# A change to a kernel

A Trainium2 kernel in raw Bass. Each change is traced through the code before it is run; then its result is given, and at the end why.

## The inputs

From the reference program:

~~~python
D_MODEL = 1024
BATCH = 1
SEQ = 512
DEPTH = 2
CHUNK = 64
D_MIX = D_MODEL
CONV_CH = D_MIX // 4
CONV_WIDTH = 31
HEAD_DIM = 64
N_Q_HEADS = (D_MIX // 2) // HEAD_DIM
N_KV_HEADS = 2
Q_PER_KV = N_Q_HEADS // N_KV_HEADS
ATTN_WIDTH = N_Q_HEADS * HEAD_DIM
KV_WIDTH = N_KV_HEADS * HEAD_DIM
WINDOW = 128
WINDOW_CHUNKS = WINDOW // CHUNK
ROPE_THETA = 500000.0
ROPE_DIM = HEAD_DIM // 4
GMLP_WIDTH = D_MIX // 4
GMLP_HEADS = 4
GMLP_HEAD_DIM = GMLP_WIDTH // GMLP_HEADS
GMLP_BLOCK = 128
OFF_CONV = 0
OFF_Q = OFF_CONV + 2 * CONV_CH
OFF_K = OFF_Q + ATTN_WIDTH
OFF_V = OFF_K + KV_WIDTH
OFF_GMLP = OFF_V + KV_WIDTH
D_IN = OFF_GMLP + 2 * GMLP_WIDTH
N_EXPERTS = 16
N_GROUPS = 4
EXPERTS_PER_GROUP = N_EXPERTS // N_GROUPS
TOP_K = 2
D_EXPERT = D_MODEL // 2
LN_EPS = 1e-5
DN_ALPHA = (2 * DEPTH) ** 0.25
DN_BETA = (8 * DEPTH) ** -0.25
kernel_name = 'hybrid_conv_swa_gmlp_moe_block'
_drawn_inputs = setup_inputs
def setup_inputs(seed: int = 0) -> dict:
    key = jax.random.key(seed)
    ks = jax.random.split(key, 24)
    f32 = jnp.float32
    def nrm(k, shape, scale):
        return jax.random.normal(k, shape, f32) * scale
    return {
        'x': nrm(ks[0], (BATCH, SEQ, D_MODEL), 1.0),
        'w_in': nrm(ks[1], (DEPTH, D_MODEL, D_IN), D_MODEL ** -0.5),
        'b_in': nrm(ks[2], (DEPTH, D_IN), 0.02),
        'conv_w': nrm(ks[3], (DEPTH, CONV_WIDTH, CONV_CH), CONV_WIDTH ** -0.5),
        'conv_b': nrm(ks[4], (DEPTH, CONV_CH), 0.02),
        'conv_ln_g': 1.0 + nrm(ks[5], (DEPTH, CONV_CH), 0.02),
        'conv_ln_b': nrm(ks[6], (DEPTH, CONV_CH), 0.02),
        'attn_sinks': nrm(ks[7], (DEPTH, N_Q_HEADS), 0.5),
        'gmlp_ln_g': 1.0 + nrm(ks[8], (DEPTH, GMLP_WIDTH), 0.02),
        'gmlp_ln_b': nrm(ks[9], (DEPTH, GMLP_WIDTH), 0.02),
        'gmlp_w_s': nrm(ks[10], (DEPTH, GMLP_HEADS, GMLP_BLOCK, GMLP_BLOCK), GMLP_BLOCK ** -0.5),
        'gmlp_b_s': 1.0 + nrm(ks[11], (DEPTH, GMLP_HEADS, GMLP_BLOCK), 0.02),
        'w_out': nrm(ks[12], (DEPTH, D_MIX, D_MODEL), (D_MIX ** -0.5) * DN_BETA),
        'b_out': nrm(ks[13], (DEPTH, D_MODEL), 0.02),
        'ln_mix_g': 1.0 + nrm(ks[14], (DEPTH, D_MODEL), 0.02),
        'ln_mix_b': nrm(ks[15], (DEPTH, D_MODEL), 0.02),
        'w_router': nrm(ks[16], (D_MODEL, N_EXPERTS), D_MODEL ** -0.5),
        'router_bias': nrm(ks[17], (N_EXPERTS,), 0.01),
        'exp_w_gate': nrm(ks[18], (DEPTH, N_EXPERTS, D_MODEL, D_EXPERT), D_MODEL ** -0.5),
        'exp_w_up': nrm(ks[19], (DEPTH, N_EXPERTS, D_MODEL, D_EXPERT), D_MODEL ** -0.5),
        'exp_w_down': nrm(ks[20], (DEPTH, N_EXPERTS, D_EXPERT, D_MODEL), (D_EXPERT ** -0.5) * DN_BETA),
        'ln_ffn_g': 1.0 + nrm(ks[21], (DEPTH, D_MODEL), 0.02),
        'ln_ffn_b': nrm(ks[22], (DEPTH, D_MODEL), 0.02),
    }
def setup_inputs(seed=0):
    import zlib
    import numpy as np
    out = dict(_drawn_inputs(seed))
    spreads = {}
    factors = {'conv_b': 3.059,
     'conv_ln_g': 4.06,
     'conv_ln_b': 5.261,
     'attn_sinks': 29.626,
     'gmlp_ln_g': 5.831,
     'gmlp_ln_b': 7.469,
     'gmlp_b_s': 5.387}
    for name, (base, spread) in spreads.items():
        noise = np.random.default_rng([zlib.crc32(name.encode()), seed]).standard_normal(out[name].shape)
        drawn = base * np.exp(spread * noise) if base else spread * noise
        out[name] = __import__('jax').numpy.asarray(drawn.astype(out[name].dtype))
    for name, factor in factors.items():
        out[name] = (out[name] * factor).astype(out[name].dtype)
    return out
~~~

## The kernel

This version passes the check below. Parts that the changes do not touch are left out, as marked.

~~~python
from contextlib import ExitStack
import numpy as np
import concourse.bass as bass
from concourse import mybir
F32 = mybir.dt.float32
BF16 = mybir.dt.bfloat16
I32 = mybir.dt.int32
F32R = mybir.dt.float32r
ALU = mybir.AluOpType
ACT = mybir.ActivationFunctionType
AX = mybir.AxisListType
P = 128
D = 1024
KD = D // P
T = 512
TT = T // P
DEPTH = 2
# ... lines 18 to 27 left out
E = 16
# ... lines 29 to 33 left out
ALPHA = (2 * DEPTH) ** 0.25
PIECE = 256
NPIECE = D_IN // PIECE
MAXCH = 64
CH = 64
# ... lines 39 to 42 left out
K_ID, K_IOTA, K_SUM, K_KG, K_TOK, K_OFF, K_LAST = 0, 128, 256, 272, 276, 284, 285
NCONST = 289
# ... lines 45 to 52 left out
def build(nc, a):
    ctx = ExitStack()
    with ctx:
# ... lines 56 to 63 left out
        slot.append([sb(f"w_{n}2", [P, 4096]) for n in ("gate", "up", "down")])
        wh = [shared(f"wh{i}", pieces_at + 16384 * i, 2048, F32R) for i in range(SLOTS)]
        wl = [shared(f"wl{i}", pieces_at + 16384 * i + 8192, 2048, F32R) for i in range(SLOTS)]
        xT_at = nc.sbuf_base
        moex = sb("moex", [P, KD * T])
        xTh = shared("xTh", xT_at, KD * T, F32R)
        low_at = nc.sbuf_base
        moew = sb("moew", [P, KD * T])
        xTl = shared("xTl", low_at, KD * T, F32R)
        xtok = sb("xtok", [P, TT, D])
# ... lines 74 to 80 stand in the diff
        silu = moemem[0:64, 2048:2560]
        he = moex[:, 1792:2048]
        qr = slot[0][0][:, 0:2048].rearrange("p (m t) -> p m t", m=4)
        gv = slot[0][0][:, 2048:3072].rearrange("p (j c) -> p j c", j=TT)
        kr = slot[0][0][:, 3072:3584]
        rows3 = slot[0][0][:, 0:3072].rearrange("p (r n) -> p r n", r=3)
# ... lines 87 to 90 left out
        ycomb = [slot[1][1][:, D * j:D * j + D] for j in range(TT)]
# ... lines 92 to 108 left out
        cst = sb("cst", [P, NCONST])
        col = sb("col", [P, NCOL])
        wr = moemem[:, 2048:2048 + KD * E].rearrange("p (k e) -> p k e", k=KD)
        ident = cst[:, K_ID:K_ID + P]
# ... lines 113 to 116 left out
        small = sb("small", [P, 160])
        startf = sb("startf", [P, DEPTH, E + 1])
        starti = sb("starti", [P, DEPTH * (E + 1)], I32)
        toki = sb("toki", [P, MAXCH], I32)
        gatef = sb("gatef", [P, MAXCH])
        gather_idx = sb("gather_idx", [P, 1], I32)
        scatter_idx = sb("scatter_idx", [P, 1], I32)
        idle = sb("idle", [P, 2])
        eps = small[:, 0:1]
        mhalf = small[:, 1:5]
        bn6 = small[:, 8:20]
        mv = small[:, 20:28]
# ... lines 129 to 136 stand in the diff
        lg, ex, sel, lose, key, oh1, oh2, kk = (
            scr[:, 64 * i:64 * i + 64].rearrange("p (j e) -> p j e", j=TT) for i in range(8))
        oh12 = scr[:, 320:448].rearrange("p (r n) -> p r n", r=2)
        pr = scr[:, 512:608].rearrange("p (g m) -> p g m", m=6)
        gsc, gkey, ing = (scr[:, 608 + 16 * i:624 + 16 * i].rearrange("p (j g) -> p j g", j=TT) for i in range(3))
        r4 = [scr[:, 656 + 4 * i:660 + 4 * i] for i in range(6)]
# ... lines 143 to 163 left out
        bank = [ctx.enter_context(nc.psum_tensor(f"bank{i}", [P, 512], F32)) for i in range(8)]
        x1d = [nc.dram_tensor(f"x1_rows{l}", [T, D], F32, kind="Internal").ap() for l in range(DEPTH)]
        yd = [nc.dram_tensor(f"y_rows{l}", [T, D], F32, kind="Internal").ap() for l in range(DEPTH)]
# ... lines 167 to 205 left out
        idx_set, gathered, first_in, dst_set, scattered = (
            sem(n) for n in ("idx_set", "gathered", "first_in", "dst_set", "scattered"))
        gather_sent, scatter_sent = sem("gather_sent"), sem("scatter_sent")
        xg_moved, xg_turned, xgT_set = sem("xg_moved"), sem("xg_turned"), sem("xgT_set")
        wide_half, wide_first, wide_done, narrow_done = sem("wide_half"), sem("wide_first"), sem("wide_done"), sem("narrow_done")
        silu_set, he_set, he_turned, heT_set, y_set = (
            sem(n) for n in ("silu_set", "he_set", "he_turned", "heT_set", "y_set"))
        y_in = [sem(f"y_in{i}") for i in range(TT)]
        row_set = [sem(f"row_set{j}") for j in range(TT)]
        zero_set, y_zeroed, x1_in = sem("zero_set"), sem("y_zeroed"), sem("x1_in")
        last_set, y_added = sem("last_set"), sem("y_added")
# ... lines 217 to 225 left out
        def first_chunk(eng, l, e):
            return eng.value_load(starti[0:1, bass.ds(l * (E + 1) + e, 1)], min_val=l * E + e,
                                  max_val=(l + 1) * (MAXCH // DEPTH - 1) - (E - e))
        def turned(q, j, i):
            return bank[2 * j + i] if q % 2 else bank[4 * i + j]
        def shifted(l, ffn):
            return (0, 2) if ffn and l + 1 < DEPTH else (0, 1, 2)
# ... lines 233 to 240 left out
        def _(sp):
# ... lines 242 to 268 left out
            def load_rows(l):
                sp.wait_ge(wide_done, first_chunk(sp, l, E - 2) * 2)
                for j in range(TT):
                    sp.dma_start(ycomb[j], x1d[l][P * j:P * j + P, :]).then_inc(x1_in, 16)
            def zero_choices():
                sp.wait_ge(zero_set, 1)
                for l in range(DEPTH):
                    for j in range(TT):
                        sp.dma_start(yd[l][P * j:P * j + P, :], moemem[:, 0:D]).then_inc(y_zeroed, 16)
            for l in range(DEPTH):
                if l == 0:
# ... lines 280 to 285 left out
                    sp.sem_inc(wraw_in[0], 16)
                    sp.dma_start(col[:, :], a["cols"][l]).then_inc(col_in, 16)
                    load_piece(l, 1)
                    sp.dma_start(cst[:, :], a["const"]).then_inc(const_in, 16)
# ... lines 290 to 334 left out
                starts = [first_chunk(sp, l, e) for e in range(1, E - 1)]
# ... lines 336 to 341 left out
                if l + 1 == DEPTH:
                    load_rows(l)
            for j in range(TT):
                sp.wait_ge(row_set[j], DEPTH)
# ... lines 346 to 348 left out
        def _(pe):
# ... lines 350 to 353 left out
            def project(l):
# ... lines 355 to 419 left out
                scores(l, 0)
# ... lines 421 to 423 left out
                scores(l, 1)
                turn_probs(l, 0)
# ... lines 426 to 429 left out
                scores(l, 2)
            def turn_values(l):
# ... lines 432 to 435 left out
                for j in range(TT):
                    mm = pe.transpose(bank[6][:, P * j:P * j + P], vT[:, P * j:P * j + P], ident)
                mm.then_inc(v_turned, 1)
            def turn_gates(l):
                pe.wait_ge(proj_act, l * len(PROJ_ACT) + PROJ_ACT.index(11) + 1)
                for j in range(TT):
                    for m in range(2):
                        mm = pe.transpose(bank[2 + j // 2][:, GM * (j % 2) + P * m:GM * (j % 2) + P * m + P],
                                          gvT[:, m, P * j:P * j + P], ident)
# ... lines 445 to 464 left out
            def scores(l, b):
                n = TT * l + b
                if b == 0:
                    pe.wait_ge(rot_used, 5 * (l + 1))
                    pe.wait_ge(mask_set, l + 1)
                else:
                    pe.wait_ge(p_done, n)
                for m in range(4):
                    for c in (2 * b, 2 * b + 1):
                        for g in range(2):
                            o, h = (64, 64) if c == 0 else (0, P)
                            mm = pe.matmul(bank[4 + g][64 * (c % 2):64 * (c % 2) + 64, P * m + o:P * m + P],
                                           qr[64 * g:64 * g + 64, m, 64 * c:64 * c + 64],
                                           kr[64 * g:64 * g + 64, 64 * c + 64 - h:64 * c + 64], start=True, stop=True)
                            if m == 3:
                                mm.then_inc(s_done, 1)
            def turn_probs(l, b):
                n = TT * l + b
                pe.wait_ge(pn_done, n + 1)
                if b == 0:
                    pe.wait_ge(v_set, l + 1)
                    pe.wait_ge(cen_set, 2 * (l + 1))
                else:
                    pe.wait_ge(pt_act, n)
                    pe.wait_ge(pt_dve, n)
                if b == 1:
                    pe.wait_ge(conv_norm, 2 * (l + 1))
                for h in range(NQ):
                    mm = pe.transpose(bank[6 + h // 4][:, P * (h % 4):P * (h % 4) + P], Pm[b % 2][:, h, :], ident)
                mm.then_inc(pt_done, 1)
            def attend(l, b):
                n = TT * l + b
                pe.wait_ge(pt_act, n + 1)
                pe.wait_ge(pt_dve, n + 1)
                if b > 0:
                    pe.wait_ge(o_low, n)
                else:
                    pe.wait_ge(voff_in, 32 * (l + 1))
                    pe.wait_ge(gvh_set, l + 1)
                for c in range(2):
                    for g in range(2):
                        mm = pe.matmul(bank[3][64 * g:64 * g + 64, 256 * c:256 * c + 256],
                                       vmem[:, 1 - c, b, 64 * g:64 * g + 64],
                                       PT[:, 4 * g:4 * g + 4, 64 * c:64 * c + 64], start=True, stop=True)
                mm.then_inc(o_done, 1)
            def spatial(l, m):
                pe.wait_ge(gvn_set, l + 1)
                pe.wait_ge(gm_in, 96 * (l + 1))
                pe.wait_ge(ws_zeroed, l + 1)
                if m == 1:
                    pe.wait_ge(gm_raw, 2 * l + 1)
                for j in range(TT):
                    for g in range(2):
                        h = 2 * m + g
                        mm = pe.matmul(bank[2][64 * g:64 * g + 64, P * j:P * j + P], gv[:, j, 64 * h:64 * h + 64],
                                       wsT[:, h, :], start=True, stop=True)
                mm.then_inc(gm_done, 1)
# ... lines 522 to 535 left out
            def out_first(l, j):
                if j == 0:
                    pe.wait_ge(proj_act, len(PROJ_ACT) * (l + 1))
                    pe.wait_ge(conv_low, 2 * (l + 1))
                if j == 2:
                    pe.wait_ge(gm_raw, 2 * (l + 1))
                pe.wait_ge(o_low, TT * l + j + 1)
                mm = out_rows(l, 0, j, 0, 6)
                if j == TT - 1:
                    mm.then_inc(op_quarter, 1)
            def out_second(l):
                pe.wait_ge(gm_low, 2 * (l + 1))
                for j in range(TT):
                    out_rows(l, 0, j, 6, KD).then_inc(op_half, 1)
                for j in range(TT):
                    out_rows(l, 1, j, 0, KD).then_inc(op_done, 1)
                    if j >= 2:
                        turn(2 * l, j - 2)
            def turn(q, j):
                if q % 2:
                    pe.wait_ge(row_set[j], q // 2 + 1)
                else:
                    pe.wait_ge(ln_out, TT * (q // 2) + j + 1)
                for k in range(KD):
                    mm = pe.transpose(turned(q, j, k // 4)[:, P * (k % 4):P * (k % 4) + P],
                                      xtok[:, j, P * k:P * k + P], ident)
                mm.then_inc(tr_done, 1)
            def logits_high(l, j):
                if j == 0:
                    pe.wait_ge(tr_low, 2 * (TT * 2 * l + 1))
                elif j == 1:
                    pe.wait_ge(tr_high, 2 * (TT * 2 * l + 2))
                else:
                    pe.wait_ge(tr_low, 2 * (TT * 2 * l + 2))
                    pe.wait_ge(tr_high, 2 * (TT * 2 * l + j + 1))
                pe.wait_ge(wr_low, 1)
                for k in range(KD):
                    pe.matmul(bank[score_bank(j)][0:2 * E, 0:P], wrs[:, k, :], xparts[0][:, k, P * j:P * j + P],
                              start=(k == 0), stop=False)
            def logits_low(l, j):
                pe.wait_ge(tr_low, 2 * (TT * 2 * l + j + 1))
                for k in range(KD):
                    mm = pe.matmul(bank[score_bank(j)][0:E, 0:P], wrp[0][:, k, :], xparts[1][:, k, P * j:P * j + P],
                                   start=False, stop=(k == KD - 1))
                mm.then_inc(lgT_done, 1)
            def turn_scores(l):
                for j in range(TT):
                    pe.wait_ge(lgT_set, TT * l + j + 1)
                    mm = pe.matmul(bank[2][:, E * j:E * j + E], lgT[:, P * j:P * j + P],
                                   cst[0:2 * E, K_SUM:K_SUM + E], start=True, stop=True)
                mm.then_inc(lg_done, 1)
            def route(l):
                idle_products(24)
                pe.wait_ge(rt_sel, l + 1)
                for j in range(TT + 1):
                    own = j < TT
                    for i in range(j):
                        mm = pe.matmul(bank[2][:, E * j:E * j + E], onesb[:, :], selb[:, i, :],
                                       start=(i == 0), stop=(not own and i == j - 1))
                    if own:
                        pe.matmul(bank[2][:, E * j:E * j + E], utri[:, :], selb[:, j, :], start=(j == 0), stop=True)
                mm.then_inc(rk_done, 1)
                pe.wait_ge(first_hot, l + 1)
                for j in range(TT):
                    mm = pe.matmul(bank[1][:, 0:2], hot_first[:, j, :, :], tok_r[:, 2 * j:2 * j + 2],
                                   start=(j == 0), stop=(j == TT - 1))
                mm.then_inc(first_done, 1)
                idle_products(16)
                pe.wait_ge(start_set, l + 1)
                starts = [first_chunk(pe, l, e) for e in range(6)]
                for q in range(2 * TT):
                    if q % TT == 0:
                        pe.wait_ge(rt_hot, 2 * l + q // TT + 1)
                    mm = pe.matmul(bank[3][:, 0:MAXCH], hot_slot[:, q, :, :], hot_rows[:, q, :],
                                   start=(q == 0), stop=(q == 2 * TT - 1))
                mm.then_inc(tab_done, 1)
                starts += [first_chunk(pe, l, e) for e in range(6, 12)]
                return starts
            def late_tables(l):
                pe.wait_ge(rt_late, l + 1)
                for q in range(2 * TT):
                    mm = pe.matmul(bank[6][:, 0:2 * MAXCH], hot_slot[:, q, :, :], hot_gate[:, q, :],
                                   start=(q == 0), stop=(q == 2 * TT - 1))
                mm.then_inc(late_done, 1)
            def idle_products(n):
                for _ in range(n):
                    pe.matmul(bank[7][:, 0:256], wrs[:, 0:4, :], wrs[:, :, :], start=True, stop=True)
            def turn_gathered(l):
                for i in range(4):
                    mm = pe.transpose(bank[4][:, P * i:P * i + P], xg[:, P * i:P * i + P], ident)
                mm.then_inc(xg_turned, 1)
            def turn_hidden(c, i):
                pe.wait_ge(he_set, c * 4 + 2 * (i + 1))
                pe.transpose(bank[2 + i][:, 0:P], he[:, P * i:P * i + P], ident).then_inc(he_turned, 1)
            def widen(e, k, i):
                w = weights(e, k // 4)[:, k % 4, :]
                x = xgT[:, k % 4, k // 4, :]
                return [pe.matmul(bank[i][CH * n:CH * n + CH, 0:256], x, w[:, 512 * n + 256 * i:512 * n + 256 * i + 256],
                                  start=(k == 0), stop=(k == KD - 1)) for n in range(2)]
            def narrow(e, k):
                wd = weights(e, DOWN)
                return [pe.matmul(bank[5][CH * n:CH * n + CH, :], heT[:, k, :], wd[:, k, 512 * n:512 * n + 512],
                                  start=(k == 0), stop=(k == KF - 1)) for n in range(2)]
            def chunk(l, e, c):
                weights_in(pe, l, e, HIGH_K)
                pe.wait_ge(xgT_set, c + (l + 1))
                for k in range(4):
                    for i in range(2):
                        mms = widen(e, k, i)
                for mm in mms:
                    mm.then_inc(wide_half, 1)
                weights_in(pe, l, e, LOW_K)
                for i, done in ((0, wide_first), (1, wide_done)):
                    for k in range(4, KD):
                        mms = widen(e, k, i)
                    for mm in mms:
                        mm.then_inc(done, 1)
                turn_hidden(c, 0)
                pe.wait_ge(xg_moved, c * 2 + 2)
                turn_gathered(l)
                weights_in(pe, l, e, DOWN)
                pe.wait_ge(y_set, c + 1)
                pe.wait_ge(heT_set, c * 2 + 1)
                narrow(e, 0)
                turn_hidden(c, 1)
                narrow(e, 1)
                pe.wait_ge(heT_set, c * 2 + 2)
                narrow(e, 2)
                for mm in narrow(e, 3):
                    mm.then_inc(narrow_done, 1)
            def add_choices(l, end):
                def whole(j, h):
                    if h == 0:
                        pe.wait_ge(y_in[j], 16 * (l + 1))
# ... lines 670 to 730 stand in the diff
                return col[:, C_BIN + i:C_BIN + i + 1]
            def tile(l, t):
                act.wait_ge(proj_done, PROJ * l + t + 1)
                return bank[t if t < 4 else t % 2][:, :]
            def piece(l, q):
                n = PIECES * l + q
# ... lines 737 to 742 left out
            def project(l):
                if l == 0:
# ... lines 745 to 751 left out
                    act.sem_inc(piece_high, 1)
# ... lines 753 to 756 left out
                for m in range(2):
# ... lines 758 to 762 left out
                    act.sem_inc(proj_act, 1)
# ... lines 764 to 850 left out
            def gathered_turned(c, l):
                act.wait_ge(xg_turned, c + (l + 1))
                act.activation(xgT, bank[4][:, :].rearrange("p (i h s) -> p i h s", i=4, h=2), ACT.Copy)\
                   .then_inc(xgT_set, 1)
            def gate_silu(c, i):
                act.wait_ge((wide_first, wide_done)[i], c * 2 + 2)
                act.activation(silu[:, 256 * i:256 * i + 256], bank[i][CH:P, 0:256], ACT.Silu).then_inc(silu_set, 1)
            def result(c, b):
                act.wait_ge(narrow_done, c * 2 + 2)
                act.activation(ysb[b], bank[5][:, :], ACT.Copy, scale=gatef[:, bass.ds(c, 1)]).then_inc(y_set, 1)
            def chunk(l, c, last):
                gate_silu(c, 0)
                gate_silu(c, 1)
                gathered_turned(c + 1, l)
                act.wait_ge(late_set, l + 1)
                if last and l + 1 < DEPTH:
                    act.wait_ge(narrow_done, first_chunk(act, l, E - 1) * 2)
                    piece(l + 1, 0)
                    piece(l + 1, 1)
                if not last:
                    act.wait_ge(scattered, (c + 2) * 16)
                result(c, 1 if last else 0)
            act.sem_inc(y_set, 1)
            act.sem_inc(silu_set, 2)
            for l in range(DEPTH):
                project(l)
# ... lines 877 to 903 left out
                first, end = first_chunk(act, l, 0), first_chunk(act, l, E)
                gathered_turned(first, l)
                with act.Fori(first, end - 1) as c:
                    chunk(l, c, False)
                chunk(l, end - 1, True)
                if l + 1 < DEPTH:
# ... lines 910 to 920 left out
        def _(dve):
            chain = [0]
            def link(x):
                chain[0] += 1
                x.then_inc(dve_chain, 1)
                dve.wait_ge(dve_chain, chain[0])
# ... lines 927 to 932 left out
            def rope(l, n, x):
                dve.wait_ge(rot_done, 5 * l + n + 1)
                dve.wait_ge(mixc_in, 16 * (l + 1))
                link(dve.tensor_tensor(tmp[:, 0:T], bank[4 + n % 2][:, :], sinT, ALU.mult))
                link(dve.tensor_tensor(x, x, cosT, ALU.mult))
                link(dve.tensor_tensor(x, x, tmp[:, 0:T], ALU.add))
                dve.sem_inc(rot_used, 1)
            def gate_conv(l, m):
                dve.wait_ge(proj_done, PROJ * l + 2 * m + 2)
                dve.wait_ge(sig_set, 2 * l + m + 1)
                link(dve.scalar_tensor_tensor(glu[:, m, TAPS - 1:], bank[2 * m + 1][:, :],
                                              col[:, C_BIN + 2 * m + 1:C_BIN + 2 * m + 2], u[:, m, :], ALU.add, ALU.mult))
                dve.sem_inc(proj_dve, 1)
                dve.sem_inc(glu_read, 1)
            def taps(m, lo, hi):
                w = C_CW + TAPS * m
                acc = [bank[6 - 4 * m][:, :], bank[7 - 4 * m][:, :]]
                for k in range(lo, hi):
                    x, wk, o = glu[:, m, k:k + T], col[:, w + k:w + k + 1], acc[k % 2]
                    if k == 0:
                        y = dve.tensor_scalar(o, x, wk, col[:, C_CB + m:C_CB + m + 1], ALU.mult, ALU.add)
                    elif k == 1:
                        y = dve.tensor_scalar(o, x, wk, None, ALU.mult)
                    else:
                        y = dve.scalar_tensor_tensor(o, x, wk, o, ALU.mult, ALU.add)
# ... lines 958 to 960 left out
                if hi == TAPS:
                    dve.wait_ge(dve_chain, chain[0])
                    dve.sem_inc(odd_taps, 1)
            def join_taps(l, m):
                dve.wait_ge(odd_copied, 2 * l + m + 1)
                dve.tensor_tensor(cv[:, m, :], bank[6 - 4 * m][:, :], cv[:, m, :], ALU.add).then_inc(conv_acc, 1)
            def softmax_max(l, b):
# ... lines 968 to 973 left out
                link(dve.scalar_tensor_tensor(smax[i], smax[i], HD ** -0.5, col[:, C_SINK:C_SINK + NQ],
                                              ALU.mult, ALU.max))
                dve.tensor_scalar(snmax[i], smax[i], -1.0, None, ALU.mult)
                link(dve.tensor_tensor(ses[i], col[:, C_SINK:C_SINK + NQ], smax[i], ALU.subtract))
                dve.sem_inc(s_max, 1)
            def softmax_norm(l, b):
# ... lines 980 to 982 left out
                link(dve.tensor_tensor(ssum[i], ssum[i], ses[i], ALU.add))
                link(dve.reciprocal(ssum[i], ssum[i]))
                dve.tensor_tensor(Pm[i], Pm[i], ssum[i].unsqueeze(2).broadcast_to([P, NQ, P]), ALU.mult).then_inc(pn_done, 1)
# ... lines 986 to 991 left out
            def gmlp(l, m):
                dve.wait_ge(gm_done, 2 * l + m + 1)
                bc = bsp[:, m, :].unsqueeze(1).broadcast_to([P, TT, P])
                ps = bank[2][:, :].rearrange("p (j i) -> p j i", j=TT)
                link(dve.tensor_tensor(gmr[:, m, :].rearrange("p (j i) -> p j i", j=TT), ps, bc, ALU.add))
                dve.tensor_tensor(gmr[:, m, :], gmr[:, m, :], u[:, m, :], ALU.mult).then_inc(gm_raw, 1)
# ... lines 998 to 1017 left out
            def norm_in(l, j, ffn):
                q = 2 * l + ffn
                if ffn:
                    dve.wait_ge(y_added, 2 * (TT * l + j + 1))
# ... lines 1022 to 1026 left out
                link(dve.tensor_scalar(ve[:, j:j + 1], mv[:, 2 * j + 1:2 * j + 2],
                                       EPS / ALPHA ** 2 if ffn else EPS, None, ALU.add))
                dve.sem_inc(ln_var, 1)
            def add_mix(l, j, n):
                x = xtok[:, j, 512 * n:512 * n + 512]
                link(dve.scalar_tensor_tensor(x, x, ALPHA, bank[4 * n + j][:, :], ALU.mult, ALU.add))
                link(dve.bn_stats(bnm[j][:, 6 * n:6 * n + 6], x))
            def norm_out(l, j, ffn):
                q = TT * (2 * l + ffn) + j
                dve.wait_ge(ln_rstd, q + 1)
                dve.wait_ge(ln_norm, q + 1)
                if not ffn:
                    dve.wait_ge(ln_out, TT * l + j)
# ... lines 1040 to 1054 stand in the diff
                    norm_in(l, j, 0)
                    dve.scalar_tensor_tensor(xtok[:, j, :], xtok[:, j, :], mv[:, 2 * j:2 * j + 1],
                                             rows3[:, 1, :], ALU.subtract, ALU.mult).then_inc(ln_norm, 1)
                    if j == TT - 1:
                        norm_out(l, j, 0)
                    if j >= 2:
                        columns_low(2 * l, j - 2)
            def norm_ffn(l, j):
                norm_in(l, j, 1)
                for h in range(2):
                    c = slice(512 * h, 512 * h + 512)
                    x = dve.scalar_tensor_tensor(xtok[:, j, c], bank[2 * j + h][:, :], mv[:, 2 * j:2 * j + 1],
                                                 rffn[:, 0, c], ALU.subtract, ALU.mult)
# ... lines 1068 to 1070 left out
            def bc3(x, n):
                return x.unsqueeze(2).broadcast_to([P, x.shape[1], n])
            def route(l):
# ... lines 1074 to 1079 left out
                dve.sem_inc(rt_sub, 1)
                dve.wait_ge(rt_exp, l + 1)
                link(dve.tensor_reduce(tot, ex, AX.X, ALU.add))
                rb = col[:, C_RB:C_RB + E].unsqueeze(1).broadcast_to([P, TT, E])
                link(dve.tensor_tensor(sel, rb, bc3(tot, E), ALU.mult))
                link(dve.tensor_tensor(sel, ex, sel, ALU.add))
                s4 = sel.rearrange("p j (g m) -> p (j g) m", g=G)
                dve.tensor_tensor(pr[:, :, 0:3], s4[:, :, 0:3], s4[:, :, 1:4], ALU.add)
                dve.tensor_tensor(pr[:, :, 3:5], s4[:, :, 0:2], s4[:, :, 2:4], ALU.add)
                dve.tensor_tensor(pr[:, :, 5:6], s4[:, :, 0:1], s4[:, :, 3:4], ALU.add)
# ... lines 1090 to 1094 left out
                dve.tensor_reduce(lose.rearrange("p j e -> p (j e)"),
                                  beat.rearrange("p g (e f) -> p (g e) f", f=EG), AX.X, ALU.add)
                link(dve.tensor_reduce(gsc.rearrange("p j g -> p (j g)"), pr, AX.X, ALU.max))
                link(dve.tensor_reduce(m1, gsc, AX.X, ALU.max))
                link(dve.tensor_tensor(gkey, gsc, bc3(m1, G), ALU.is_equal))
                link(dve.tensor_tensor(gkey, gkey, cst[:, K_KG:K_KG + G].unsqueeze(1).broadcast_to([P, TT, G]), ALU.mult))
                link(dve.tensor_reduce(m1, gkey, AX.X, ALU.max))
                link(dve.tensor_tensor(gkey, gkey, bc3(m1, G), ALU.is_equal))
                own = gkey.rearrange("p j g -> p (j g)").unsqueeze(2).broadcast_to([P, TT * G, EG])
                by_group = [x.rearrange("p j (g m) -> p (j g) m", g=G) for x in (lose, selb[:, :, :], oh1, oh2)]
                link(dve.scalar_tensor_tensor(by_group[1], by_group[0], 2.0, own, ALU.is_lt, ALU.mult))
                dve.sem_inc(rt_sel, 1)
# ... lines 1107 to 1110 left out
                dve.tensor_scalar(away, selb[:, :, 0], 1.0, 1000.0, ALU.subtract, ALU.mult)
                dve.memset(zero16, 0.0)
                dve.scalar_tensor_tensor(by_group[2], by_group[0], 1.0, own, ALU.is_lt, ALU.mult)
                link(dve.scalar_tensor_tensor(by_group[3], by_group[0], 1.0, own, ALU.is_equal, ALU.mult))
                dve.wait_ge(rk_done, l + 1)
                iota = cst[:, K_IOTA:K_IOTA + P]
                rank = bank[2][:, 0:TT * E].rearrange("p (j e) -> p j e", j=TT)
                link(dve.tensor_tensor(rank0, rank[:, :, 0], away, ALU.add))
                slots = iota[:, 0:CH].unsqueeze(1).unsqueeze(1).broadcast_to([P, TT, 2, CH])
                dve.tensor_tensor(hot_first, slots,
                                  rank0.unsqueeze(2).unsqueeze(3).broadcast_to([P, TT, 2, CH]), ALU.is_equal)\
# ... lines 1122 to 1124 left out
                link(dve.tensor_scalar(counted, cnt, float(CH - 1), None, ALU.add))
                link(dve.tensor_scalar(counted, counted, CHLOG, None, ALU.logical_shift_right))
                link(dve.tensor_scalar(nch, counted, 1.0, None, ALU.max))
                link(dve.tensor_tensor_scan(startf[:, l, 1:E + 1], nch, zero16, startf[:, l, 0:1], ALU.add, ALU.add))
                dve.tensor_copy(starti[:, l * (E + 1):(l + 1) * (E + 1)], startf[:, l, :]).then_inc(start_set, 1)
                dve.wait_ge(first_done, l + 1)
                dve.tensor_tensor(first_tok[:, :], bank[1][:, 0:1], cst[:, K_OFF:K_OFF + 1], ALU.add).then_inc(first_set, 1)
                stb = startf[:, l, 0:E].unsqueeze(1).broadcast_to([P, TT, E])
                link(dve.scalar_tensor_tensor(comb.rearrange("p (j e) -> p j e", j=TT), stb, float(CH), rank,
                                              ALU.mult, ALU.add))
                link(dve.tensor_tensor(kk2, comb.unsqueeze(1).broadcast_to([P, 2, TT * E]), oh12, ALU.mult))
                link(dve.tensor_reduce(place, kk2.rearrange("p r (j e) -> p (r j) e", j=TT), AX.X, ALU.add))
                whole, chunk_of, slot_of = (placei[:, 8 * i:8 * i + 8] for i in range(3))
                link(dve.tensor_copy(whole, place))
                dve.tensor_scalar(chunk_of, whole, CHLOG, None, ALU.logical_shift_right)
                link(dve.tensor_scalar(slot_of, whole, CH - 1, None, ALU.bitwise_and))
                link(dve.tensor_tensor(hot_chunk, iota[:, 0:MAXCH].unsqueeze(1).broadcast_to([P, 8, MAXCH]),
                                       bc3(chunk_of, MAXCH), ALU.is_equal))
                link(dve.tensor_tensor(hot_rows, hot_chunk, bc3(cst[:, K_TOK:K_TOK + 8], MAXCH), ALU.mult))
                for h in range(2):
                    at = slot_of[:, TT * h:TT * h + TT].unsqueeze(2).unsqueeze(3).broadcast_to([P, TT, 2, CH])
                    dve.tensor_tensor(hot_slot[:, TT * h:TT * h + TT, :, :], slots, at, ALU.is_equal).then_inc(rt_hot, 1)
                link(dve.tensor_tensor(kk2, ex.rearrange("p j e -> p (j e)").unsqueeze(1).broadcast_to([P, 2, TT * E]),
                                       oh12, ALU.mult))
                link(dve.tensor_reduce(gt, kk2.rearrange("p r (j e) -> p (r j) e", j=TT), AX.X, ALU.add))
                dve.wait_ge(tab_done, l + 1)
                link(dve.tensor_scalar(toki[:, :], bank[3][:, 0:MAXCH], cst[:, K_OFF:K_OFF + 1], None, ALU.add))
                dve.sem_inc(tab_set, 1)
                link(dve.tensor_tensor(m1, gt[:, 0:TT], gt[:, TT:2 * TT], ALU.add))
                link(dve.reciprocal(m1, m1))
                dve.scalar_tensor_tensor(gt[:, 0:TT], gt[:, 0:TT], 1.0 / ALPHA, m1, ALU.mult, ALU.mult)
                link(dve.scalar_tensor_tensor(gt[:, TT:2 * TT], gt[:, TT:2 * TT], 1.0 / ALPHA, m1, ALU.mult, ALU.mult))
                link(dve.tensor_copy(gt_high, gt))
                link(dve.tensor_tensor(gt, gt, gt_high.bitcast(F32), ALU.subtract))
                dve.tensor_tensor(hot_gate[:, :, 0:MAXCH], hot_chunk, bc3(gt_high.bitcast(F32), MAXCH), ALU.mult)
                dve.tensor_tensor(hot_gate[:, :, MAXCH:2 * MAXCH], hot_chunk, bc3(gt, MAXCH), ALU.mult)                   .then_inc(rt_late, 1)
            def late_out(l):
                dve.wait_ge(late_done, l + 1)
                dve.tensor_reduce(gatef[:, :], bank[6][:, 0:2 * MAXCH].rearrange("p (h c) -> p c h", h=2), AX.X, ALU.add)                   .then_inc(late_set, 1)
            def hidden(c, i):
                dve.wait_ge(silu_set, c * 2 + (i + 3))
                for b in range(2):
                    dve.tensor_tensor(he[CH * b:CH * b + CH, P * i:P * i + P], bank[i][0:CH, P * b:P * b + P],
                                      silu[:, 256 * i + P * b:256 * i + P * b + P], ALU.mult).then_inc(he_set, 1)
            def hidden_turned(c, i):
                dve.wait_ge(he_turned, c * 2 + (i + 3))
                dve.tensor_copy(heT[:, 2 * i:2 * i + 2, :], bank[2 + i][:, 0:P].rearrange("p (k s) -> p k s", k=2))\
                   .then_inc(heT_set, 1)
            def move_gathered(c, l):
                dve.wait_ge(gathered, c * 16)
                dve.wait_ge(xg_turned, c + l)
                dve.tensor_copy(gather_idx[:, :], toki[:, bass.ds(c + 1, 1)]).then_inc(xg_moved, 1)
                dve.tensor_copy(xg, xg_next).then_inc(xg_moved, 1)
            def chunk(l, c):
                for i in range(2):
                    hidden(c, i)
                    hidden_turned(c, i)
# ... lines 1182 to 1185 left out
            dve.sem_inc(eps_set, 1)
# ... lines 1187 to 1193 left out
            dve.sem_inc(piece_low, 1)
            piece_lows(0, 1)
            for l in range(DEPTH):
# ... lines 1197 to 1214 left out
                dve.sem_inc(mask_set, 1)
# ... lines 1216 to 1219 left out
                dve.sem_inc(v_set, 1)
# ... lines 1221 to 1230 left out
                dve.tensor_scalar(cve, bank[7][:, 0:TT], EPS, None, ALU.add).then_inc(cvar_set, 1)
# ... lines 1232 to 1235 left out
                link(dve.tensor_scalar(ve, mv.rearrange("p (j s) -> p s j", s=2)[:, 1, :], EPS, None, ALU.add))
                dve.sem_inc(gvar_set, 1)
                dve.wait_ge(crs_set, l + 1)
                dve.scalar_tensor_tensor(diag, ident.unsqueeze(1).broadcast_to([P, TT, P]), float(CONV),
                                         crs.unsqueeze(2).broadcast_to([P, TT, P]), ALU.mult, ALU.mult)\
                   .then_inc(diag_set, 1)
                dve.wait_ge(grstd_set, l + 1)
                for j in range(TT):
                    link(dve.tensor_scalar(gv[:, j, :], gsrc[j], mv[:, 2 * j:2 * j + 1], rstd[:, j:j + 1],
                                           ALU.subtract, ALU.mult))
                dve.sem_inc(gvh_set, 1)
                dve.wait_ge(spread_done, l + 1)
                dve.wait_ge(cen_set, 2 * (l + 1))
                for m in range(2):
                    dve.tensor_tensor(cv[:, m, :], cv[:, m, :], bank[7][:, :], ALU.mult).then_inc(conv_norm, 1)
# ... lines 1251 to 1267 left out
                if l == 0:
                    dve.wait_ge(wr_high, 1)
                    dve.wait_ge(const_in, 16)
                    dve.tensor_copy(tok_r[:, :].rearrange("p (j n) -> p j n", j=TT), bc3(cst[:, K_TOK:K_TOK + TT], 2))
# ... lines 1272 to 1282 left out
                route(l)
                late_out(l)
                dve.wait_ge(start_set, l + 1)
                first, end = first_chunk(dve, l, 0), first_chunk(dve, l, E)
                move_gathered(first + 1, l)
                with dve.Fori(first, end - 1) as c:
                    chunk(l, c)
                    move_gathered(c + 2, l)
                chunk(l, end - 1)
                hot_last(l, end)
                if l + 1 < DEPTH:
# ... lines 1294 to 1297 left out
                if l + 1 < DEPTH:
# ... lines 1299 to 1302 left out
                if l + 1 < DEPTH:
# ... lines 1304 to 1306 left out
        def _(pool):
            chain = [0]
            def link(x):
                chain[0] += 1
                x.then_inc(pool_chain, 1)
                pool.wait_ge(pool_chain, chain[0])
# ... lines 1313 to 1317 left out
            def norm(l, ffn):
# ... lines 1319 to 1323 left out
                def shift(j):
                    if j in shifted(l, ffn):
                        pool.wait_ge(ln_scaled, before + shifted(l, ffn).index(j) + 1)
                        pool.tensor_tensor(xtok[:, j, :], xtok[:, j, :], rffn[:, 1, :] if ffn else rows3[:, 2, :], ALU.add)\
# ... lines 1328 to 1330 left out
                for j in range(TT):
                    if not ffn:
                        spread_of(j)
                    elif l + 1 == DEPTH:
# ... lines 1335 to 1343 left out
                if ffn and l + 1 < DEPTH:
# ... lines 1345 to 1350 left out
                gather_rows(l, xg_next, gather_idx).then_inc(gathered, 16)
            def scatter(l):
                pool.sem_inc(scatter_sent, 1)
                pool.indirect_dma_start(y_halves[l], bass.IndirectOffsetOnAxis(ap=scatter_idx[:, :], axis=0), ysb[0], None,
                                        bounds_check=2 * T - 1, oob_is_err=False, compute_op=ALU.add).then_inc(scattered, 16)
            def gather_rows(l, to, rows):
# ... lines 1357 to 1370 stand in the diff
                if l == 0:
                    pool.wait_ge(piece_low, 2)
                for q in range(2 if l == 0 else 3, 7):
                    piece_lows(l, q)
                pool.wait_ge(mask_set, l + 1)
                piece_lows(l, 7)
# ... lines 1377 to 1386 left out
                for i, op in ((0, ALU.mult), (1, ALU.add)):
                    link(pool.tensor_tensor(gv, gv, rowm[:, GM * i:GM * i + GM].unsqueeze(1).broadcast_to([P, TT, GM]), op))
                pool.sem_inc(gvn_set, 1)
# ... lines 1390 to 1393 left out
                link(pool.tensor_scalar(rows3[:, 0, :], rows3[:, 0, :], 1.0 / ALPHA, None, ALU.mult))
# ... lines 1395 to 1398 left out
                for j in range(TT):
                    pool.tensor_tensor(xtok[:, j, :], xtok[:, j, :], rows3[:, 0, :], ALU.add).then_inc(xb_done, 1)
                norm(l, 0)
                pool.wait_ge(x1_stored, 16 * TT * (l + 1))
                pool.memset(scatter_idx[:, :], 2 * OOB).then_inc(dst_set, 1)
                pool.wait_ge(first_set, l + 1)
                gather_rows(l, xg, first_tok).then_inc(first_in, 16)
                pool.wait_ge(tab_set, l + 1)
                first, end = first_chunk(pool, l, 0), first_chunk(pool, l, E)
                pool.tensor_copy(gather_idx[:, :], toki[:, bass.ds(first + 1, 1)]).then_inc(idx_set, 1)
                pool.wait_ge(idx_set, l + 1)
# ... lines 1410 to 1423 stand in the diff
                if l + 1 < DEPTH:
                    pool.wait_ge(piece_low, (PIECES - 1) * (l + 1) + 1)
                    piece_lows(l + 1, 1)
                norm(l, 1)
def constants():
    c = np.zeros((P, NCONST), np.float32)
# ... lines 1430 to 1433 left out
    c[:, K_IOTA:K_IOTA + P] = p[None, :]
# ... lines 1435 to 1439 left out
    c[:, K_OFF] = 2 * OOB + p // CH
    for j in range(TT):
        c[:, K_LAST + j] = -(P * j + (p // CH) / 2)
# ... lines 1443 to 1456 left out
def kernel(**inputs):
# ... lines 1458 to 1469 left out
    def columns(v):
        return v.reshape(DEPTH, -1, P).transpose(0, 2, 1)
    conv_w = x["conv_w"].transpose(0, 2, 1).reshape(DEPTH, 2, P, TAPS).transpose(0, 2, 1, 3).reshape(DEPTH, P, 2 * TAPS)
    percol = np.concatenate([
        columns(b_in), conv_w, columns(x["conv_b"]), columns(x["conv_ln_g"]), columns(x["conv_ln_b"]),
        np.broadcast_to(x["attn_sinks"][:, None, :], (DEPTH, P, NQ)),
        np.broadcast_to(x["router_bias"][None, None, :], (DEPTH, P, E))], axis=2)
    const, mixc = constants()
    def paired(w):
        n = w.shape[-2] // (2 * P)
        return w.reshape(DEPTH * E, n, 2, P, D).transpose(0, 1, 3, 2, 4).reshape(DEPTH * E, n * 2 * P, D)
# ... lines 1481 to 1498 left out
~~~

## The check

Each version is built for the chip and then run in the instruction-level simulator with its race detector on. The run must end, and the outputs must be finite and agree with the reference within bounds. A version can fail by a data race, a semaphore race, a deadlock, NaN or inf, wrong values, a read of memory that it has not written, or a refusal by the build. The simulator fills memory that was never written with NaN and refuses most reads of bytes that still belong to an earlier tile.

## Change 1, to the kernel above

~~~diff
--- before.py
+++ after.py
@@ -74,7 +74,7 @@
         xparts = [x[:, :].rearrange("p (k t) -> p k t", k=KD) for x in (xTh, xTl)]
         xgT = moex[:, 0:512].rearrange("p (i h s) -> p i h s", i=4, h=2)
         heT = moex[:, 512:768].rearrange("p (k s) -> p k s", k=KF)
-        last_hot = moex[:, 768:1792].rearrange("p (b j t) -> p b j t", b=2, j=TT)
+        last_hot = moex[:, 768:1280].rearrange("p (j t) -> p j t", j=TT)
         moemem = sb("moemem", [P, 2560])
         xg_next, xg = moemem[:, 0:512], moemem[:, 512:1024]
         ysb = [moemem[:, 1024:1536], moemem[:, 1536:2048]]
@@ -129,8 +129,8 @@
         ve = small[:, 28:32]
         rstd = small[:, 32:36]
         cve, crs = small[:, 36:40], small[:, 40:44]
-        last_tok = small[:, 44:46]
-        last_at = small[:, 104:112].rearrange("p (b j) -> p b j", b=2)
+        last_tok = small[:, 44:45]
+        last_at = small[:, 104:108]
         bnm = [small[:, 112 + 12 * j:124 + 12 * j] for j in range(TT)]
         smax, snmax, ses, ssum = ([small[:, 48 + 32 * b + 8 * i:56 + 32 * b + 8 * i] for b in range(2)]
                                   for i in range(4))
@@ -670,61 +670,21 @@
                     if 2 * j + h == 4:
                         pe.wait_ge(xgT_set, end + (l + 1))
                     pe.matmul(bank[2 * j + h][:, :], ident, ycomb[j][:, 512 * h:512 * h + 512], start=True, stop=False)
-                def chosen(j, b):
+                def chosen(j):
                     for h in range(2):
-                        mm = pe.matmul(bank[2 * j + h][:, :], last_hot[CH * h:CH * h + CH, b, j, :],
-                                       ysb[b][CH * h:CH * h + CH, :], start=False, stop=(b == 1))
-                        if b == 1:
-                            mm.then_inc(y_added, 1)
-                whole(0, 0)
-                whole(0, 1)
+                        pe.matmul(bank[2 * j + h][:, :], last_hot[CH * h:CH * h + CH, j, :],
+                                  ysb[1][CH * h:CH * h + CH, :], start=True, stop=False)
+                def whole(j):
+                    pe.wait_ge(y_in[j], 16 * (l + 1))
+                    for h in range(2):
+                        pe.matmul(bank[2 * j + h][:, :], ident, ycomb[j][:, 512 * h:512 * h + 512],
+                                  start=False, stop=True).then_inc(y_added, 1)
                 pe.wait_ge(last_set, l + 1)
-                chosen(0, 0)
+                pe.wait_ge(xgT_set, end + (l + 1))
                 pe.wait_ge(y_set, end + 1)
-                chosen(0, 1)
-                for j in range(1, TT):
-                    for h in range(2):
-                        whole(j, h)
-                    for b in range(2):
-                        chosen(j, b)
-            pe.sem_inc(he_turned, 2)
-            for l in range(DEPTH):
-                project(l)
-                attend(l, 0)
-                turn_probs(l, 1)
-                scores(l, 3)
-                spatial(l, 0)
-                attend(l, 1)
-                turn_probs(l, 2)
-                out_first(l, 0)
-                spatial(l, 1)
-                attend(l, 2)
-                out_first(l, 1)
-                turn_probs(l, 3)
-                out_first(l, 2)
-                attend(l, 3)
-                out_first(l, 3)
-                out_second(l)
-                logits_high(l, 0)
-                logits_low(l, 0)
-                logits_high(l, 1)
-                turn(2 * l, 2)
-                turn(2 * l, 3)
-                logits_low(l, 1)
-                for j in (2, 3):
-                    logits_high(l, j)
-                    logits_low(l, j)
-                turn_scores(l)
-                starts = route(l)
-                pe.wait_ge(first_in, 16 * (l + 1))
-                turn_gathered(l)
-                late_tables(l)
-                for e in range(E):
-                    if len(starts) <= E:
-                        starts.append(first_chunk(pe, l, len(starts)))
-                    with pe.Fori(starts[e], starts[e + 1]) as c:
-                        chunk(l, e, c)
-                add_choices(l, starts[E])
+                for j in range(TT):
+                    chosen(j)
+                    whole(j)
         @block.scalar
         def _(act):
             def bias(i):
@@ -1040,15 +1000,10 @@
                 dve.scalar_tensor_tensor(xtok[:, j, :], xtok[:, j, :], rstd[:, j:j + 1], rffn[:, 1, :] if ffn else rows3[:, 2, :],
                                          ALU.mult, ALU.add).then_inc(row_set[j] if ffn else ln_out, 1)
             def hot_last(l, end):
-                for b in range(2):
-                    link(dve.tensor_scalar(last_tok[:, b:b + 1], toki[:, bass.ds(end - (2 - b), 1)], 0.5, None, ALU.mult))
-                link(dve.tensor_tensor(last_at, last_tok.unsqueeze(2).broadcast_to([P, 2, TT]),
-                                       cst[:, K_LAST:K_LAST + TT].unsqueeze(1).broadcast_to([P, 2, TT]), ALU.add))
-                for b in range(2):
-                    x = dve.tensor_tensor(last_hot[:, b, :, :],
-                                          cst[:, K_IOTA:K_IOTA + P].unsqueeze(1).broadcast_to([P, TT, P]),
-                                          last_at[:, b, :].unsqueeze(2).broadcast_to([P, TT, P]), ALU.is_equal)
-                x.then_inc(last_set, 1)
+                link(dve.tensor_scalar(last_tok, toki[:, bass.ds(end - 1, 1)], 0.5, None, ALU.mult))
+                link(dve.tensor_scalar(last_at, cst[:, K_LAST:K_LAST + TT], last_tok[:, 0:1], None, ALU.add))
+                dve.tensor_tensor(last_hot, cst[:, K_IOTA:K_IOTA + P].unsqueeze(1).broadcast_to([P, TT, P]),
+                                  last_at.unsqueeze(2).broadcast_to([P, TT, P]), ALU.is_equal).then_inc(last_set, 1)
             def norm_mix(l):
                 dve.wait_ge(rows_in, 32 * l + 16)
                 for j in range(TT):
@@ -1357,14 +1312,17 @@
                 pool.sem_inc(gather_sent, 1)
                 return pool.indirect_dma_start(to, None, x1_halves[l], bass.IndirectOffsetOnAxis(ap=rows[:, :], axis=0),
                                                bounds_check=2 * T - 1, oob_is_err=False)
+            def send(l, n):
+                pool.wait_ge(scattered, n * 16)
+                pool.tensor_copy(scatter_idx[:, :], toki[:, bass.ds(n - 2, 1)]).then_inc(dst_set, 1)
+                pool.wait_ge(dst_set, n)
+                pool.wait_ge(y_set, n)
+                scatter(l)
             def chunk(l, c):
                 pool.wait_ge(xg_moved, c * 2 + 2)
                 gather(c + 2, l)
-                pool.wait_ge(scattered, (c + 1) * 16)
-                pool.tensor_copy(scatter_idx[:, :], toki[:, bass.ds(c - 1, 1)]).then_inc(dst_set, 1)
-                pool.wait_ge(dst_set, c + 1)
-                pool.wait_ge(y_set, c + 1)
-                scatter(l)
+                send(l, c + 1)
+            pool.sem_inc(scattered, 16)
             link(pool.memset(moemem[:, 0:1536], 0.0))
             pool.sem_inc(zero_set, 1)
             for l in range(DEPTH):
@@ -1410,14 +1368,13 @@
                 gather(first + 1, l)
                 pool.wait_ge(y_zeroed, 16 * TT * DEPTH)
                 pool.wait_ge(dst_set, first + 1)
-                for _ in range(2):
-                    scatter(l)
+                scatter(l)
                 pool.wait_ge(xg_moved, first * 2 + 2)
                 gather(first + 2, l)
                 with pool.Fori(first + 1, end - 1) as c:
                     chunk(l, c)
-                pool.wait_ge(scattered, end * 16)
-                pool.sem_inc(dst_set, 1)
+                send(l, end)
+                pool.wait_ge(scattered, (end + 1) * 16)
                 pool.wait_ge(x1_in, 16 * TT * (l + 1))
                 for j in range(TT):
                     pool.dma_start(ycomb[j], yd[l][P * j:P * j + P, :], accum_op=ALU.add).then_inc(y_in[j], 16)
~~~

### Trace

1. The hunks, in order.
   - Layout: `last_hot` shrinks from `moex[:, 768:1792]` (b, j, t) to `moex[:, 768:1280]` (j, t).
   - Small columns: `last_tok` becomes one column, 44:45. `last_at` becomes four columns, 104:108.
   - TensorE: inside `add_choices`, `chosen(j)` now comes first with `start=True` and reads only `ysb[1]`. A second `whole(j)` closes each group and increments `y_added`. In the same hunk every line from `pe.sem_inc(he_turned, 2)` through `add_choices(l, starts[E])` carries a minus.
   - VectorE: `hot_last` builds one selection, for chunk `end - 1`.
   - Pool, definitions: `send(l, n)` is factored out, and `pool.sem_inc(scattered, 16)` is added at the start.
   - Pool, layer body: one dummy scatter instead of two, a `send(l, end)` after the loop, a wait for `(end + 1) * 16`, and the bare `sem_inc(dst_set, 1)` removed.

2. Layout. `last_hot` has 4 * 128 = 512 columns, and 768:1280 is 512 wide. `he` starts at 1792, so nothing new overlaps. `last_at` 104:108 holds four values and stays below `bnm` at 112. `last_tok` 44:45 stays below 48. These are subsets of the old ranges.

3. `hot_last` on VectorE. `last_tok` = 0.5 * toki[end-1], linked. `last_at` = `cst[:, K_LAST:K_LAST + TT]` plus the per-partition scalar `last_tok[:, 0:1]`, linked. The wait matters because the Trainium skill (VectorE: DVE Perf Modes) says a same-engine read of a [P,1] scalar without a semaphore is stale. `link` increments `dve_chain` and waits for it, so that closes. The comparison has shape [P, 4, 128] on all sides. One increment of `last_set` per layer matches the wait for `l + 1`.

4. Pool counts, taking layer 0 with first = 0.
   - `sem_inc(scattered, 16)` gives 16.
   - `memset(scatter_idx)` brings `dst_set` to 1, and the wait for first + 1 = 1 is met.
   - The dummy scatter brings `scattered` to 32.
   - First loop trip, c = 1: `send(l, 2)` waits for `scattered` 32, sets the index from toki[0], brings `dst_set` to 2, waits for `y_set` 2, and scatters to 48.
   - `y_set` starts at 1 and chunk 0's `result` makes it 2, so the rows of chunk 0 are ready.
   - Middle trip c: `send(l, c + 1)` waits for (c+1)*16, reached by the previous scatter, and sends chunk c - 1.

5. Last Pool trips. The loop ends at c = end - 2 with `send(l, end - 1)`, which sends chunk end - 3 and brings `scattered` to end*16. `send(l, end)` waits for exactly that, reads toki[end-2], brings `dst_set` to end, waits for `y_set` = end (chunk end - 2), and scatters to (end+1)*16, which the next wait demands. The next layer's memset makes `dst_set` end + 1, equal to its first + 1. The removed bare increment is therefore replaced by the one inside `send`.

6. Does ScalarE overwrite `ysb[0]` while a scatter reads it? `chunk(l, c, False)` waits for `scattered` (c+2)*16. For c = 0 that is 32, the dummy. For c = 1 it is 48, chunk 0's scatter complete. For c = end - 2 it is end*16, chunk end - 3's scatter. The final chunk writes `ysb[1]`. Each overwrite follows the full count of 16 for the last reader. Closed for the printed lines.

7. `add_choices` as text. The old `def whole(j, h)` stays as context with its nested body and is shadowed by `def whole(j)`; Python accepts that. For each (j, h), `chosen` opens bank 2j + h with `start=True` and `whole` closes it, so one group is open per bank at a time. `y_added` rises by 2 per j, 8 per layer, matching the VectorE wait `2 * (TT * l + j + 1)`. `ysb[1]` is covered by `y_set` = end + 1, the last `result`. As a definition this is sound.

8. Who calls it? The hunk header reads `-670,61 +670,21`, a net loss of 40 lines, and the next header moves from 1040 to 1000, also 40. The text after `chosen(j)` / `whole(j)` goes straight to the context line `@block.scalar`. The question is whether the driver loop is put back elsewhere. No plus line in any hunk contains `project(l)`, `route(l)`, `pe.Fori` or `add_choices(`. The other added code lies in the layout and small-column lines and in the VectorE and Pool sections. So in the new file the TensorE function defines its helpers, and the printed part calls none of them.

9. Consequences of an idle TensorE. The increments of `pt_done`, `o_done`, `gm_done`, `op_done`, `tr_done`, `lgT_done`, `rk_done`, `first_done`, `tab_done`, `xg_turned`, `narrow_done` and `y_added` all sit in bodies no longer called. ScalarE's `tile` executes `act.wait_ge(proj_done, PROJ * l + t + 1)`, at least 1. The producing line in `project` is left out, but `project` is a TensorE helper and its only printed call was the removed one. VectorE's `gate_conv` waits for `proj_done` 2 in layer 0, and `rope` waits for `rot_done` 1.

10. Could an unseen line rescue it? Lines 350 to 353 come before `def project(l)` and could at most be a small prologue. Even so, `y_added` is incremented only by `whole` inside `add_choices`, and VectorE's `norm_in` with ffn waits for `y_added` of at least 2. `row_set` follows from that normalisation, and the sync queue's closing `sp.wait_ge(row_set[j], DEPTH)` needs 2. That wait stays unmet on every schedule.

11. How does each queue stop? Pool runs its zero memset, `sem_inc(zero_set, 1)` and some preparation, then stands at `pool.wait_ge(mask_set, l + 1)` at the latest, since `mask_set` comes after VectorE work on projections. Sync loads pieces until a reuse wait. ScalarE and VectorE stand at their first projection wait.

12. Does another fault come before the stop? The new `sem_inc(scattered, 16)` is the first printed increment of that semaphore, and the first scatter comes after `dst_set` and later waits in the same queue, so no wait has two possible sources. No PSUM read gets past its wait, so no unwritten bank is read. An engine with few or no instructions is nothing the Trainium skill calls illegal, and the removed lines add no operand for the build to refuse.

13. Weighing. The scatter rework and the single selection trace as consistent. The decisive fault is the missing TensorE driver loop: the semaphores raised by its helpers stay at zero while ScalarE, VectorE, Pool and sync wait on them, on every schedule. The forecast is a hang, met at the first projection waits of layer 0.

Verdict before the run: it deadlocks (chance of passing: 2 in 100).

### Result

The version deadlocked.

~~~text
DeadlockException: Deadlock detected!
simulate(): machine quiescent with 11 timeline(s) still parked — deadlock:
  The program has branches, so an instruction said to be still to come may never run.
  Core 0: ACT is stuck at I-727 (Activation, kernel.py:721): proj_done (Sem140) is 0 and must be >= 1. Nothing found on this core adds to it.
  Core 0: DVE is stuck at I-1297 (EventSemaphore, just before kernel.py:903): proj_done (Sem140) is 0 and must be >= 2. Nothing found on this core adds to it.
  Core 0: PE is stuck at I-3105 (EventSemaphore): barrier_Pool_Activation_PE_DVE_SP_release (Sem97) is 0 and must be >= 1. PL I-3112 (EventSemaphore) would add 4, but comes 187 instructions after I-2710, where PL is stuck.
  Core 0: PL is stuck at I-2710 (TensorTensor, kernel.py:1271): piece_high (Sem137) is 2 and must be >= 3. ACT I-731 (Activation, kernel.py:702) would add 1, but comes 2 instructions after I-727, where ACT is stuck; 19 more instructions would add to it.
  Core 0: SP is stuck at I-85 (DM
~~~

## Trying a fix

Steps 8, 9 and 13 found this: nothing calls the TensorE helpers. ACT I-727 and DVE I-1297 wait on proj_done, which stays 0 with nothing adding; PE is already at its closing barrier. The repair must put the removed driver loop back. The message is cut at SP.

~~~diff
--- before.py
+++ after.py
@@ -686,4 +686,42 @@
                     chosen(j)
                     whole(j)
+            pe.sem_inc(he_turned, 2)
+            for l in range(DEPTH):
+                project(l)
+                attend(l, 0)
+                turn_probs(l, 1)
+                scores(l, 3)
+                spatial(l, 0)
+                attend(l, 1)
+                turn_probs(l, 2)
+                out_first(l, 0)
+                spatial(l, 1)
+                attend(l, 2)
+                out_first(l, 1)
+                turn_probs(l, 3)
+                out_first(l, 2)
+                attend(l, 3)
+                out_first(l, 3)
+                out_second(l)
+                logits_high(l, 0)
+                logits_low(l, 0)
+                logits_high(l, 1)
+                turn(2 * l, 2)
+                turn(2 * l, 3)
+                logits_low(l, 1)
+                for j in (2, 3):
+                    logits_high(l, j)
+                    logits_low(l, j)
+                turn_scores(l)
+                starts = route(l)
+                pe.wait_ge(first_in, 16 * (l + 1))
+                turn_gathered(l)
+                late_tables(l)
+                for e in range(E):
+                    if len(starts) <= E:
+                        starts.append(first_chunk(pe, l, len(starts)))
+                    with pe.Fori(starts[e], starts[e + 1]) as c:
+                        chunk(l, e, c)
+                add_choices(l, starts[E])
         @block.scalar
         def _(act):
~~~

The loop feeds proj_done and every later TensorE count again, and seeds he_turned with 2. The new scatter schedule now runs for the first time. Its counts close: scattered ends each layer at (end + 1) * 16, dst_set at end, and scatter_sent keeps its total of one per chunk. The remaining risk is a left-out wait on scatter_sent, which rises one scatter later inside the loop. A pass is likely. Chance of passing: 86 in 100.

The patched version stopped with an error in the simulator.

~~~text
RuntimeError: Attempt to update semaphore #222 scattered in software dma but it must start at 0 and instead its value is 16
~~~

### A second try, on top of the first

The run shows the first fault gone and a second one that it hid: with TensorE driven, Pool now reaches its first scatter. The message says that semaphore #222, scattered, must start at 0 for a software DMA but holds 16. Those 16 come from the change's line pool.sem_inc(scattered, 16), which runs before any scatter. The Trainium skill, in DMA: Bandwidth & Descriptors, also asks for 0 at the first DMA use. The repair must supply that count by a DMA instead: layer 0 waits for 32 before its first real scatter, in send(l, 2) and in ScalarE's chunk for c = 0. A second dummy scatter in layer 0 supplies it, as the old version did, and keeps every wait as written. Layer 1 starts at (end + 1) * 16 and needs only one.

~~~diff
--- before.py
+++ after.py
@@ -1361,5 +1361,4 @@
                 gather(c + 2, l)
                 send(l, c + 1)
-            pool.sem_inc(scattered, 16)
             link(pool.memset(moemem[:, 0:1536], 0.0))
             pool.sem_inc(zero_set, 1)
@@ -1407,5 +1406,6 @@
                 pool.wait_ge(y_zeroed, 16 * TT * DEPTH)
                 pool.wait_ge(dst_set, first + 1)
-                scatter(l)
+                for _ in range(2 if l == 0 else 1):
+                    scatter(l)
                 pool.wait_ge(xg_moved, first * 2 + 2)
                 gather(first + 2, l)
~~~

scattered is now 0 at its first DMA and 32 after the two dummies, so the waits of send, ScalarE and the layer end keep their arithmetic. Both dummies use out-of-range rows and read ysb[0], as in the passing version. scatter_sent now follows the old count inside the loops and ends a layer one higher, a small risk if a left-out line waits on it. Numerical or race faults later in the run remain possible. Chance of passing: 87 in 100.

The patched version passed the check.

The pass confirms both repairs together: the restored driver feeds the waits, and `scattered` is first raised by a DMA. The restored driver alone was run in the first try and met the second fault; the change to `scattered` was not run without the driver, and the patched version was not run on a chip. The patch cures both faults. It gives up the single dummy scatter in layer 0; lowering the `scattered` waits of `send`, ScalarE's `chunk` and the layer end by 16 would likely keep it. The risk named for `scatter_sent` concerned left-out lines.

## Why change 1 failed

Two rules decide the case. The first follows from the code: a wait on a semaphore that no issued instruction raises never ends. Before the change, the driver part from `pe.sem_inc(he_turned, 2)` to `add_choices(l, starts[E])` issued the instructions that raise those counts. A chip would hang too, since the Trainium skill's page Debugging Trainium Hangs names unsatisfiable semaphore waits as a cause; not run there.

The second rule is that a semaphore raised by a software DMA must be 0 at its first such DMA, as the simulator enforced here; the Trainium skill's DMA page states it for DMA semaphores in general. Before the change, no printed line added to `scattered` except the scatters, whose two dummies per layer supplied the head start that the waits count on. The deadlock hid this fault, because Pool stopped before its first scatter.

The trace in hindsight. The forecast was right. Step 8 decided it: the header's loss of 61 - 21 = 40 lines, with no plus line restoring the driver.

Steps 9 and 10 rested partly on the left-out body of `project` and on lines 350 to 353; the deadlock message bears them out. Step 11's account of the sync queue was in part a guess.

Step 12 weighed `pool.sem_inc(scattered, 16)` for its sources but passed over the rule that a software DMA's semaphore must start at 0. The first try's forecast passed over it too, and its run met it. So step 13 was wrong to call the scatter rework consistent, and the dummy scatter of step 4 would be refused instead of bringing `scattered` to 32. Step 13 also has Pool waiting on a semaphore that a TensorE helper raises; the message shows Pool at `piece_high`, which ScalarE raises, so Pool is held only indirectly. Apart from where the first 16 comes from, the scatter counts of steps 4 to 6 hold: the patched version keeps them, with a second dummy scatter in layer 0 in place of the increment, and passes.

To carry over. When a diff rewrites a helper at the end of an engine's function, check that the calls below it survive: compare the hunk header's line loss with the plus lines, and look for the caller of each semaphore's producer. When it adds a bare increment of a semaphore that software DMAs raise, check that the semaphore is still 0 at its first DMA.
